# A change to a kernel

A Trainium2 kernel in raw Bass. Each change is traced through the code before it is run; then its result is given, and at the end why.

## The inputs

From the reference program:

~~~python
D_MODEL = 1024
BATCH = 1
SEQ = 256
DEPTH = 1
HEAD_DIM = 64
N_HEADS_MOBA = 8
N_HEADS_SB = 8
MOBA_WIDTH = N_HEADS_MOBA * HEAD_DIM
SB_WIDTH = N_HEADS_SB * HEAD_DIM
N_BRANCHES = 2
IN_WIDTH = 3 * MOBA_WIDTH + 3 * SB_WIDTH + N_BRANCHES * D_MODEL
MOBA_BLOCK = 256
MOBA_TOPK = 3
MOBA_Q_CHUNK = 16
SB_Q_BLOCK = 128
D_FF = 2816
CONV_WIDTH = 3
REL_BUCKETS = 32
REL_MAX_DIST = 128
NORM_EPS = 1e-6
NEG_INF = -1e30
DEPTH_2 = 2
GRID_W = 64
CTX_LEN = 256
EPS = 1e-6
A_WIDTH = D_MODEL // 2
A_CONV_W = 31
B_GROUPS = 4
B_WIDTH = D_MODEL // 2
B_GROUP_DIM = B_WIDTH // B_GROUPS
C_WIDTH = D_MODEL // 2
C_CONV_W = 3
N_Q_HEADS = (D_MODEL // 2) // HEAD_DIM
N_KV_HEADS = max(N_Q_HEADS // 4, 1)
Q_GROUP = N_Q_HEADS // N_KV_HEADS
ATT_WIDTH = N_Q_HEADS * HEAD_DIM
KV_WIDTH = N_KV_HEADS * HEAD_DIM
WINDOW = 128
BLOCK = 128
ROPE_BASE = 10000.0
NEG_INF_2 = -1e30
EVEN_IN = 3 * A_WIDTH + 2 * B_WIDTH
EVEN_MIX = A_WIDTH + B_WIDTH
ODD_MIX = C_WIDTH + ATT_WIDTH
def setup_inputs(seed=0):
    out = dict(first_inputs(seed))
    for name, value in second_inputs(seed + 1).items():
        if name != "x":
            out[name + "_2"] = value
    return out
def setup_inputs(seed=0):
    import zlib
    import numpy as np
    out = dict(_drawn_inputs(seed))
    spreads = {}
    factors = {'b_conv': 4.628,
     'ctx_2': 16.248,
     'c_ctx_2': 7.575,
     'e_norm_2': 8.0,
     'e_b_mod_2': 5.238,
     'e_a_conv_b_2': 8.0,
     'e_a_ln_g_2': 8.0,
     'e_a_ln_b_2': 8.0,
     'e_a_pw_b_2': 8.0,
     'o_norm_2': 7.673,
     'o_b_mod_2': 3.637,
     'o_sink_2': 8.0,
     'final_norm_2': 8.43}
    for name, (base, spread) in spreads.items():
        noise = np.random.default_rng([zlib.crc32(name.encode()), seed]).standard_normal(out[name].shape)
        drawn = base * np.exp(spread * noise) if base else spread * noise
        out[name] = __import__('jax').numpy.asarray(drawn.astype(out[name].dtype))
    for name, factor in factors.items():
        out[name] = (out[name] * factor).astype(out[name].dtype)
    return out
~~~

## The kernel

This version passes the check below. Parts that the changes do not touch are left out, as marked.

~~~python
import numpy as np
from contextlib import ExitStack
import concourse.bass as bass
from concourse import mybir
F32 = mybir.dt.float32
F32R = mybir.dt.float32r
BF16 = mybir.dt.bfloat16
ALU = mybir.AluOpType
ACT = mybir.ActivationFunctionType
AX_X = mybir.AxisListType.X
P = 128
T = 256
D = 1024
KT = D // P
HD = 64
NH = 8
FF_STEPS = 11
CHUNK = 2048
RAW = 4
SPL = 3
EPS = 1e-6
NEG = -1e30
BIG = 3.0e38
QK = 0.125
LIN_QKV, LIN_GATE, LIN_BR, LIN_OUT, LIN_FFN = 0, 12, 20, 24, 28
# ... lines 26 to 30 left out
N_LIN = LIN_OOUT + 4
W_PAIRS = 8
MOD_FIRST = 8
N_MOD = 48
LIN_OPEN = 1
# ... lines 36 to 47 left out
def stream_order():
    order = [("lin", 0)] + [("mod", m) for m in range(MOD_FIRST)]
# ... lines 50 to 56 stand in the diff
    for j in range(LIN_FFN + 1, LIN_EIN):
        n = int(j == LIN_FFN + 1 or j in [ffn_down(c) for c in range(FF_STEPS - 3)] or j in (ffn_up(10) + 1, ffn_down(10)))
        order += [("mod", m + k) for k in range(n)] + [("lin", j)]
# ... lines 60 to 67 left out
ORDER = stream_order()
RAW_OF_LIN = [0] * N_LIN
# ... lines 70 to 76 left out
VEC = {}
# ... lines 78 to 80 left out
    _at += _s
# ... lines 82 to 88 stand in the diff
    return 4 * m + 2 * t + v
def build(nc, xs_d, cond_d, vec_d, rel_d, w_d, fw_d, c0_d, c1_d, c2_d, c3_d, diff_d, out_d):
    ctx = ExitStack()
    with ctx:
        def sb(name, shape, dt=F32):
            return ctx.enter_context(nc.sbuf_tensor(name, shape, dt))
        sems = {}
        def sem(name):
            if name not in sems:
                sems[name] = ctx.enter_context(nc.semaphore(name))
            return sems[name]
# ... lines 100 to 102 left out
        h_hi = sb("h_hi", [P, KT, 2 * T], F32R)
        h_lo = sb("h_lo", [P, KT, 2 * T], F32R)
        g_hi = sb("g_hi", [P, 2, T], F32R)
        g_lo = sb("g_lo", [P, 2, T], F32R)
        xs = sb("xs", [P, KT, 2 * T])
        vec = sb("vec", [P, N_VEC])
        c0 = sb("c0", [P, N_C0])
        modv = sb("modv", [P, 4 * N_MOD])
        coef = sb("coef", [P, 48])
        small = sb("small", [P, 64])
        zeros = sb("zeros", [P, 512], BF16)
        rel = sb("rel", [33, 8])
        mask16 = sb("mask16", [P, 3 * P], BF16)
        consts = sb("consts", [P, 2048])
        cond = sb("cond", [P, 2, D])
# ... lines 118 to 125 stand in the diff
        onehot = gate[0:33, 2048:2432]
        urow = gate[0:8, 2432:2816]
        norm_tmp = att[:, 0:2048].rearrange("p (k n) -> p k n", n=T)
        gain_sq = arena[:, 4096:6144].rearrange("p (k n) -> p k n", n=T)
# ... lines 130 to 141 stand in the diff
        cg = arena[:, 3584:4096].rearrange("p (t n) -> p t n", n=T)
# ... lines 143 to 173 left out
        c3 = arena[:, 9472:9472 + N_C3]
# ... lines 175 to 181 stand in the diff
            return modv[:, mod_col(m, t, v):mod_col(m, t, v) + 1]
# ... lines 183 to 190 left out
        def halves(b):
            return b[:, 0:T], b[:, T:2 * T]
        def mod_row(base, v):
            return modv[:, 4 * base:4 * base + 16].rearrange("p (k v) -> p k v", v=2)[:, :, v]
        class Steps:
            def __init__(self, eng, name):
                self.eng, self.sem, self.base = eng, sem(name), 0
            def mark(self, ins):
                self.base += 1
                ins.then_inc(self.sem, 1)
            def value(self):
                return self.base
            def wait(self):
                self.eng.wait_ge(self.sem, self.value())
# ... lines 205 to 214 left out
        block = ctx.enter_context(nc.Block())
        @block.sync
        def _(sp):
            def load(r, slot, freed=None):
                if freed is not None:
# ... lines 220 to 233 stand in the diff
            sp.wait_ge(sem("stored"), 64)
# ... lines 235 to 246 stand in the diff
                nc.gpsimd.tensor_tensor(cv, cv, cg, ALU.mult).then_inc(sem("ffn_mult"), 1)
                pool.wait_ge(sem("g_hi_done"), c + 1)
                hi, lo = ffn_g(c)
                nc.gpsimd.tensor_tensor(lo, cv, hi.bitcast(F32), ALU.subtract).then_inc(sem("g_lo_done"), 1)
# ... lines 251 to 267 left out
            for g in range(4):
                pool.wait_ge(sem("y_b_raw"), g + 1)
                pool.wait_ge(sem("ein_evac"), 10)
                nc.gpsimd.tensor_tensor(y_b[:, g, :], y_b[:, g, :], sgate[:, 4 + g, :], ALU.mult).then_inc(sem("y_b"), 1)
        @block.scalar
        def _(act):
# ... lines 274 to 280 stand in the diff
            def split(j, slot=None, rslot=None, arrived=None):
                if isinstance(j, int):
                    if j >= N_LIN:
                        return
                    r = RAW_OF_LIN[j]
                    slot, rslot, arrived = j % SPL, r % RAW, 16 * (r // RAW + 1)
                act.wait_ge(sem(f"arrived{rslot}"), arrived)
                if not isinstance(j, int) or j >= SPL:
                    act.wait_ge(sem("lin_done"), LIN_OPEN + j - (SPL - 1))
                nc.scalar.copy(w_hi[:, slot, :], raw[:, rslot, :]).then_inc(sem("hi_done"), 1)
# ... lines 291 to 308 left out
            def shift_hi(name):
                n, s, _, (sh, v), before = NORMS[name]
                for k in range(KT):
                    act.wait_ge(sem("normed"), before + k + 1)
                    nc.scalar.activation(h_hi[:, k, s * T:(s + 1) * T], norm_tmp[:, k, :], ACT.Identity,
                                         bias=shift_col(sh, k, v), scale=1.0).then_inc(sem("norm_hi"), 1)
# ... lines 315 to 325 left out
            def load_trev(h):
                act.dma_start(trev[:, h % TREV, :], bass.AP(diff_d.tensor, 384 * h, [[1, P], [1, T]])
                              ).then_inc(sem(f"trev_loaded{h % TREV}"), 16)
            for h in range(TREV):
                load_trev(h)
# ... lines 331 to 333 left out
            for k in range(KT):
# ... lines 335 to 407 stand in the diff
            for i in range(4):
                split(LIN_BR + i + 2)
                if i == 0:
                    load_ln_exp()
                    act.wait_ge(sem("ctx_loaded"), 16)
# ... lines 413 to 427 left out
            def conv_first(which, dst, c, src=None):
                for t in range(2):
                    tile = 2 * c + t + (22 if which else 0)
                    nc.scalar.activation(dst[:, t, :], (src or bank[which])[:, t * T:(t + 1) * T], ACT.Identity,
                                         bias=col("b_conv", tile), scale=col("w_conv", 88 + tile)).then_inc(sem("tap2"), 1)
# ... lines 433 to 435 left out
                act.wait_ge(sem("lin_done"), LIN_OPEN + j + 1)
# ... lines 437 to 442 left out
                act.wait_ge(sem("lin_done"), LIN_OPEN + j + 1)
# ... lines 444 to 449 left out
                    act.wait_ge(sem("lin_done"), LIN_OPEN + ffn_down(c - 1) + 1)
                elif c == FF_STEPS - 1:
                    act.wait_ge(sem("lin_done"), LIN_OPEN + ffn_down(c - 2) + 1)
# ... lines 453 to 513 left out
                act.wait_ge(sem("lin_done"), LIN_OPEN + LIN_EIN + i + 1)
# ... lines 515 to 555 left out
            act.wait_ge(sem("lin_done"), LIN_OPEN + LIN_PW + 1)
# ... lines 557 to 577 left out
            for i in range(3):
# ... lines 579 to 581 left out
                act.wait_ge(sem("lin_done"), LIN_OPEN + j + 1)
                if i < 2:
                    nc.scalar.copy(q_raw[:, 512 * i:512 * (i + 1)], wide[:, i, :]).then_inc(sem("q_raw"), 1)
                else:
# ... lines 586 to 593 stand in the diff
                for b in range(2):
# ... lines 595 to 597 left out
                    nc.scalar.copy(w_pt[p % 2][b], bank[2 + b][:, :]).then_inc(sem("wpt_ready"), 1)
            def oin_evac(c):
                act.wait_ge(sem("lin_done"), LIN_OPEN + LIN_OIN + 3 + c + 1)
# ... lines 601 to 612 left out
            for p in range(W_PAIRS):
# ... lines 614 to 617 left out
                for b in range(2):
                    v = 2 * p + b
                    nc.scalar.activation(w_prob[p % 2][b], bank[b][:, :], ACT.Exp, bias=small[:, 16 + v:17 + v], scale=QK,
                                         accum_out=small[:, 32 + b:33 + b]).then_inc(sem("wexp"), 1)
# ... lines 622 to 650 left out
        def _(dve):
            me = Steps(dve, "dve_steps")
            def mod(m, rslot, arrived, j, slot, both=None):
                if both is None:
                    both = E_SC <= m < O_GT
                    vecs = ((0, cond_ada),) if m < E_SC else ((0, cond[:, 0, :]), (1, cond[:, 1, :]))[:1 + both]
                else:
                    vecs = ((0, cond[:, 0, :]), (1, cond[:, 1, :])) if both else ((0, cond_ada),)
                dve.wait_ge(sem(f"arrived{rslot}"), arrived)
                if not isinstance(j, int) or j >= SPL:
                    dve.wait_ge(sem("lin_done"), LIN_OPEN + j - (SPL - 1))
                if not isinstance(m, int) or m:
                    dve.wait_ge(sem("mod_done"), m)
                for v, c in vecs:
                    if v:
                        me.mark(last)
                        me.wait()
                    for t in range(2):
                        last = nc.vector.scalar_tensor_tensor(
                            w_lo[:, slot, D * t:D * (t + 1)], raw[:, rslot, D * t:D * (t + 1)], 1.0, c, ALU.mult, ALU.mult,
                            accum_out=modv[:, bass.ds(4 * m + 2 * t + v, 1)])
                last.then_inc(sem("mod_done"), 1)
            def mods_before(j):
                r, mods = RAW_OF_LIN[j] - 1, []
                while r > MOD_FIRST and ORDER[r][0] == "mod":
                    mods.insert(0, ORDER[r][1])
                    r -= 1
                return mods
            def mod_static(m, j):
                r = RAW_OF_MOD[m]
                mod(m, r % RAW, 16 * (r // RAW + 1), j, j % SPL)
            def split(j, slot=None, rslot=None, mod_before=None, done=0):
                if isinstance(j, int):
                    if j >= N_LIN:
                        return
                    slot, rslot = j % SPL, RAW_OF_LIN[j] % RAW
                if isinstance(j, int):
                    for mod_before in mods_before(j)[done:]:
                        mod_static(mod_before, j)
                    mod_before = (mods_before(j) or [None])[-1]
                if mod_before is not None:
                    dve.wait_ge(sem("mod_done"), mod_before + 1)
                dve.wait_ge(sem("hi_done"), j + 1)
                nc.vector.tensor_tensor(w_lo[:, slot, :], raw[:, rslot, :], w_hi[:, slot, :].bitcast(F32),
                                        ALU.subtract).then_inc(sem("lo_done"), 1)
# ... lines 696 to 701 left out
                dve.wait_ge(sem("mod_done"), m1)
# ... lines 703 to 731 left out
            for m in range(MOD_FIRST):
                mod(m, RAW_OF_MOD[m] % RAW, 16 * (RAW_OF_MOD[m] // RAW + 1), 1, 1)
            dve.wait_ge(sem("vec_loaded"), 16)
            mod_bias(0, 8)
# ... lines 736 to 793 stand in the diff
                if not two:
                    nc.vector.tensor_tensor(m, src, g, ALU.mult).then_inc(sem("br_evac"), 1)
# ... lines 796 to 808 left out
                    dve.wait_ge(sem("lin_done"), LIN_OPEN + LIN_OUT + i + 1)
# ... lines 810 to 814 left out
                        dve.wait_ge(sem("lin_done"), LIN_OPEN + LIN_OUT + 4)
# ... lines 816 to 819 left out
            def conv_taps(which, dst, c, src=None):
# ... lines 821 to 827 left out
                for t in range(2):
                    tile = 2 * c + t + (22 if which else 0)
                    ins = nc.vector.scalar_tensor_tensor(dst[:, t, 2:T], src[:, t * T:(t + 1) * T - 2],
# ... lines 831 to 859 left out
                        dve.wait_ge(sem("lin_done"), LIN_OPEN + LIN_EIN)
# ... lines 861 to 866 left out
            for i in range(10):
# ... lines 868 to 878 left out
                for t, k0, k1 in CONV_VECTOR.get(i, ()):
                    dve.wait_ge(sem("glu_done"), 1 if t == 0 else 2)
                    dve.wait_ge(sem("pads_set"), 2)
                    for k in range(k0, k1):
# ... lines 883 to 885 left out
                        else:
                            dve.wait_ge(sem("conv_tap"), taps)
                            ins = nc.vector.scalar_tensor_tensor(acc, src, col("a_conv_w", 4 * k + t), acc, ALU.mult, ALU.add)
# ... lines 889 to 906 left out
                    dve.wait_ge(sem("lin_done"), LIN_OPEN + LIN_PW + 1)
# ... lines 908 to 925 left out
                    dve.wait_ge(sem("lin_done"), LIN_OPEN + LIN_EOUT + i + 1)
# ... lines 927 to 937 left out
            dve.wait_ge(sem("lin_done"), LIN_OPEN + LIN_EOUT + 4)
# ... lines 939 to 980 left out
                    dve.wait_ge(sem("lin_done"), LIN_OPEN + LIN_OIN + 3 + c + 1)
# ... lines 982 to 1030 left out
                    dve.wait_ge(sem("lin_done"), LIN_OPEN + LIN_OOUT + i + 1)
# ... lines 1032 to 1036 left out
                        dve.wait_ge(sem("lin_done"), LIN_OPEN + LIN_OOUT + 4)
# ... lines 1038 to 1047 left out
        def _(pe):
# ... lines 1049 to 1058 left out
            def features(j, slot, outs, a, n, order=None, ready=None):
                pe.wait_ge(sem("lo_done"), j + 1)
                order = order or [(k, k) for k in range(KT)]
                for m in range(2):
                    for i, (k, hk) in enumerate(order):
                        if ready and m == 0:
                            ready(hk)
                        last = triple(outs[m], whl(slot, 256 * k + P * m, P), hhl(hk, a, n), i == 0, i == KT - 1)
                last.then_inc(sem("lin_done"), 1)
            def tokens(j, slot, outs, a):
                pe.wait_ge(sem("lo_done"), j + 1)
                for m in range(2):
                    for k in range(KT):
                        last = triple(outs[m], hhl(k, a + P * m, P), whl(slot, 256 * k, 256), k == 0, k == KT - 1)
                last.then_inc(sem("lin_done"), 1)
# ... lines 1074 to 1079 left out
                        last.then_inc(sem("lin_done"), LIN_OPEN)
                    if k == KT - 1:
                        last.then_inc(sem("sumsq"), 1)
            def staggered(j, first, second, ready):
# ... lines 1084 to 1091 left out
                                last.then_inc(sem("lin_done"), 1)
                for k in range(KT):
                    last = triple(second[1], whl((j + 1) % SPL, 256 * k + P, P), hhl(k, 0, T), k == 0, k == KT - 1)
                last.then_inc(sem("lin_done"), 1)
            def tile_ready(name):
                return lambda k: pe.wait_ge(sem("norm_lo"), NORMS[name][4] + k + 1)
            pe.wait_ge(sem("rel_loaded"), 32)
            pe.wait_ge(sem("rel_one"), 1)
# ... lines 1100 to 1116 stand in the diff
            def k_of(h, branch, a, b):
                t, p0 = h // 2, HD * (h % 2)
# ... lines 1119 to 1185 stand in the diff
                last.then_inc(sem("lin_done"), 1)
            pe.wait_ge(sem("gate_evac"), 8)
# ... lines 1188 to 1198 left out
                        last.then_inc(sem("lin_done"), 1)
# ... lines 1200 to 1212 left out
                    last.then_inc(sem("lin_done" if m else "out_half"), 1)
# ... lines 1214 to 1228 left out
                last.then_inc(sem("lin_done"), 1)
# ... lines 1230 to 1299 left out
                last.then_inc(sem("lin_done"), 1)
# ... lines 1301 to 1369 left out
            last.then_inc(sem("lin_done"), 1)
# ... lines 1371 to 1376 left out
            def odd_part(c, m):
# ... lines 1378 to 1386 left out
                for k in range(KT):
                    last = triple(wide[:, c % 2, m * T:(m + 1) * T], whl(j % SPL, 256 * k + P * m, P), hhl(k, 0, T),
                                  k == 0, k == KT - 1)
                if m:
                    last.then_inc(sem("lin_done"), 1)
            for m in range(2):
# ... lines 1393 to 1399 stand in the diff
                    pe.wait_ge(sem("wexp"), 3 * p - 1)
                q = slice(qt * P, (qt + 1) * P)
                keys = slice(P, 2 * P) if qt == 0 else slice(0, P)
# ... lines 1403 to 1419 left out
            def window_values(p):
                t, qt = p // 2, p % 2
# ... lines 1422 to 1458 left out
                last.then_inc(sem("lin_done"), 1)
# ... lines 1460 to 1464 left out
            for m in range(2):
# ... lines 1466 to 1469 left out
                last.then_inc(sem("lin_done" if m else "oout_half"), 1)
                sum_squares("last", range(6) if m == 0 else (6, 7))
def shape_constants():
    f = np.float32
# ... lines 1474 to 1485 stand in the diff
    large = 16 + (np.log(n_f / f(16)) / f(np.log(128 / 16)) * f(16)).astype(np.int32)
    bucket = np.where(n < 16, n, np.minimum(large, 31))
# ... lines 1488 to 1494 stand in the diff
    cos_l = (np.cos(ang) * scale).reshape(2, P, T).transpose(1, 0, 2).reshape(P, 512)
    sin_l = (-np.sin(ang) * scale).reshape(2, P, T).transpose(1, 0, 2).reshape(P, 512)
# ... lines 1497 to 1527 left out
    return np.concatenate([tiles(r) for r in m], 1)
# ... lines 1529 to 1533 left out
    xs = np.concatenate([x.T.reshape(8, P, T), cx.T.reshape(8, P, T)], 2).transpose(1, 0, 2)
    wi = a["w_in"][0]
    part = [wi[:, 512 * i:512 * (i + 1)] for i in range(6)] + [wi[:, 3072:]]
    lin = []
# ... lines 1538 to 1566 left out
    mod = sc_m + sh_m + gt_m + sh_f + sc_f + gt_f
# ... lines 1568 to 1574 left out
    bias = [ba[D:2 * D], ba[:D], ba[2 * D:3 * D], ba[3 * D:4 * D], ba[4 * D:5 * D], ba[5 * D:]]
    for b in (a["e_b_mod_2"][0], a["o_b_mod_2"][0]):
        bias += [b[D:2 * D], b[:D], b[2 * D:]]
    bias = np.repeat(tiles(np.concatenate(bias)), 2, axis=1)
# ... lines 1579 to 1586 left out
    c0, c1, c2, c3 = shape_constants()
# ... lines 1588 to 1597 left out
~~~

## The check

Each version is built for the chip and then run in the instruction-level simulator with its race detector on. The run must end, and the outputs must be finite and agree with the reference within bounds. A version can fail by a data race, a semaphore race, a deadlock, NaN or inf, wrong values, a read of memory that it has not written, or a refusal by the build. The simulator fills memory that was never written with NaN and refuses most reads of bytes that still belong to an earlier tile.

## Change 1, to the kernel above

~~~diff
--- before.py
+++ after.py
@@ -50,7 +50,7 @@
     m = MOD_FIRST
     for j in range(LIN_BR + 3):
         order += [("lin", j)] if j else []
-        n = int(j % 3 == 2) if j < LIN_GATE else 0 if j == LIN_GATE else 2 if j < LIN_BR - 1 else 1
+        n = int(j % 3 == 2 or j in (3, 6, 9)) if j < LIN_GATE else 0 if j == LIN_GATE else 2 if j in (LIN_GATE + 2, LIN_GATE + 4, LIN_GATE + 6) else 1
         order += [("mod", m + k) for k in range(n)]
         m += n
     order += [("lin", j) for j in range(LIN_BR + 3, LIN_FFN + 1)]
@@ -82,7 +82,7 @@
 N_VEC = _at
 C0 = {"ident": 0, "ones": 128}
 N_C0 = 256
-N_C1 = 1536
+N_C1 = 896
 N_C2 = 1280
 N_C3 = 896
 def mod_col(m, t, v):
@@ -118,8 +118,9 @@
         arena = sb("arena", [P, 10496])
         att = sb("att", [P, 7 * 384])
         rstd = sb("rstd", [P, 2 * T])
-        bank = [ctx.enter_context(nc.psum_tensor(f"bank{i}", [P, 512], F32)) for i in range(4)]
-        wide = ctx.enter_context(nc.psum_tensor("wide", [P, 4, 512], F32))
+        psum = ctx.enter_context(nc.psum_tensor("psum", [P, 8, 512], F32))
+        bank = [psum[:, i, :] for i in range(4)]
+        wide = psum[:, 4:8, :]
         proj = arena[:, 0:6144].rearrange("p (c n) -> p c n", n=512)
         gate = arena[:, 6144:10240]
         cond_ada = gate[:, 3072:4096]
@@ -130,12 +131,14 @@
         rstd2 = arena[:, 6144:6400]
         gain_col = small[:, 48:56]
         TREV = 3
-        trev = consts[:, 1152:1152 + TREV * T].rearrange("p (h n) -> p h n", n=T)
-        anti8, tri8, all8 = (consts[:, P * i:P * (i + 1)] for i in range(3))
-        past, bound = consts[:, 384:768], consts[:, 768:1152]
-        prob, sb_t, sb_r, sb_e = (att[:, 384 * i:384 * (i + 1)] for i in range(4))
-        pt = [att[:, 384 * 4:384 * 5], att[:, 384 * 5:384 * 6]]
-        aw = att[:, 384 * 6:384 * 7]
+        anti, tri, rest, past = (consts[:, P * i:P * (i + 1)] for i in range(4))
+        trev = consts[:, 512:512 + TREV * T].rearrange("p (h n) -> p h n", n=T)
+        scores, values = psum[:, 1:3, 0:384], bank[3]
+        prob, soft, pt = (att[:, 768 * i:768 * (i + 1)].rearrange("p (b n) -> p b n", b=2) for i in range(3))
+        aw = consts[:, 1280:2048].rearrange("p (b n) -> p b n", b=2)
+        BLOCKS = (slice(0, 128), slice(128, 384))
+        def exponents(p):
+            return wide[:, 2 * (p % 2):2 * (p % 2) + 2, 0:384]
         mix = arena[:, 0:2048]
         mix2 = arena[:, 2048:3072]
         cv = arena[:, 3072:3584].rearrange("p (t n) -> p t n", n=T)
@@ -175,7 +178,7 @@
         rope_cos, rope_sin, swap, band = c3[:, 0:256], c3[:, 256:512], c3[:, 512:640], c3[:, 640:896]
         w_prob = [[att[:, 1024 * n + 512 * b:1024 * n + 512 * (b + 1)] for b in range(2)] for n in range(2)]
         w_pt = [[consts[:, 1024 * n + 512 * b:1024 * n + 512 * (b + 1)] for b in range(2)] for n in range(2)]
-        ident16, band16 = mask16[:, 0:P], mask16[:, P:3 * P]
+        ident16, band16, past16 = mask16[:, 0:P], mask16[:, P:3 * P], mask16[:, P:2 * P]
         def col(name, i):
             return vec[:, bass.ds(VEC[name] + i, 1)]
         def modc(m, t, v=0):
@@ -220,14 +223,8 @@
                     sp.wait_ge(sem("lo_done" if freed[0] == "lin" else "mod_done"), freed[1] + 1)
                 src = w_d[bass.ds(r, 1), :, :].rearrange("a p n -> (a p) n")
                 sp.dma_start(raw[:, slot, :], src).then_inc(sem(f"arrived{slot}"), 16)
-            for r in range(MOD_FIRST + 4):
+            for r in range(len(ORDER)):
                 load(r, r % RAW, ORDER[r - RAW] if r >= RAW else None)
-            sp.wait_ge(sem("mod_done"), MOD_FIRST)
-            with sp.Fori(0, LIN_GATE // 3) as i:
-                for n in range(4):
-                    load(4 * i + MOD_FIRST + 4 + n, n, ("lin", 3 * i + n) if n < 3 else ("mod", i + MOD_FIRST))
-            for r in range(RAW_OF_LIN[LIN_GATE] + 4, len(ORDER)):
-                load(r, r % RAW, ORDER[r - RAW])
             for q in range(4):
                 sp.wait_ge(sem("last_done"), 2 * (q + 1))
                 sp.dma_start(out_d[:, 2 * q:2 * q + 2, :], xs[:, 2 * q:2 * q + 2, 0:T]).then_inc(sem("stored"), 16)
@@ -235,12 +232,6 @@
         @block.gpsimd
         def _(pool):
             pool.memset(zeros[:, :], 0.0).then_inc(sem("zeros_set"), 1)
-            for h in range(NH):
-                pool.wait_ge(sem("sb_ln"), h + 1)
-                pool.wait_ge(sem("sb_relu"), h + 1)
-                nc.gpsimd.tensor_tensor(sb_r, sb_r, sb_t, ALU.add).then_inc(sem("sb_sum"), 1)
-                pool.wait_ge(sem("sb_sum"), h + 1)
-                nc.gpsimd.tensor_tensor(sb_r, sb_r, past, ALU.mult).then_inc(sem("sb_kept"), 1)
             def product(c):
                 pool.wait_ge(sem("gelu_done"), c + 1)
                 pool.wait_ge(sem("value_conv"), c + 1)
@@ -274,7 +265,7 @@
             me = Steps(act, "act_steps")
             act.dma_start(cond_ada, bass.AP(cond_d.tensor, 0, [[0, P], [1, D]])).then_inc(sem("cond_ada_loaded"), 16)
             act.dma_start(rel[0:32, :], rel_d).then_inc(sem("rel_loaded"), 16)
-            act.dma_start(onehot, c1_d[0:33, 1152:1536]).then_inc(sem("rel_loaded"), 16)
+            act.dma_start(onehot, c1_d[0:33, 512:896]).then_inc(sem("rel_loaded"), 16)
             act.dma_start(xs[:, :, 0:T], xs_d[:, :, 0:T]).then_inc(sem("x_loaded"), 16)
             act.dma_start(c0[:, :], c0_d).then_inc(sem("c0_loaded"), 16)
             act.dma_start(vec[:, :], vec_d).then_inc(sem("vec_loaded"), 16)
@@ -335,73 +326,84 @@
                 square("mix", k)
             rstd_of("mix")
             shift_hi("mix")
-            act.dma_start(consts[:, 0:1152], c1_d[:, 0:1152]).then_inc(sem("c1_loaded"), 16)
+            act.dma_start(consts[:, 0:512], c1_d[:, 0:512]).then_inc(sem("c1_loaded"), 16)
             split(1)
-            with act.Fori(0, 2) as i:
-                for n in range(6):
-                    j = 6 * i + n
-                    r_ahead = MOD_FIRST + 4 * ((n + 2) // 3) + (n + 2) % 3
-                    split(j + 2, (n + 2) % SPL, r_ahead % RAW, 32 * i + 16 * (r_ahead // RAW + 1))
-                    act.wait_ge(sem("lin_done"), LIN_OPEN + j + 1)
-                    nc.scalar.copy(proj[:, bass.ds(j, 1), :].rearrange("p a n -> p (a n)"),
-                                   bank[n % 2][:, :]).then_inc(sem("proj_evac"), 1)
             act.dma_start(cond.rearrange("p v n -> p (v n)"),
                           bass.AP(cond_d.tensor, D, [[0, P], [1, 2 * D]])).then_inc(sem("cond_loaded"), 16)
-            act.dma_start(xs[:, :, T:2 * T], xs_d[:, :, T:2 * T]).then_inc(sem("ctx_loaded"), 16)
-            for h in range(NH + 1):
-                j = LIN_GATE + h
-                if h == 3:
+            for j in range(LIN_GATE):
+                split(j + 2)
+                if j == 6:
                     act.wait_ge(sem("cond_loaded"), 16)
                     nc.scalar.activation(cond[:, :, :], cond[:, :, :], ACT.Silu).then_inc(sem("cond_ready"), 1)
                     load_ln_exp()
-                if h < NH:
-                    act.wait_ge(sem("qk_done"), h + 1)
-                    if h + TREV < NH:
-                        load_trev(h + TREV)
-                    if h:
-                        act.wait_ge(sem("sb_sum"), h)
-                    me.mark(nc.scalar.activation(sb_t, wide[:, 2, 0:384], ACT.Abs))
-                    abs_done = me.value()
-                if h:
-                    act.wait_ge(sem("pt_done"), h)
-                    if h >= 3:
-                        act.wait_ge(sem("pv_done"), h - 2)
-                    nc.scalar.copy(pt[(h - 1) % 2], wide[:, 1, 0:384]).then_inc(sem("pt_ready"), 1)
-                if h >= 3 and h % 2:
-                    pair_hi = (h - 3) // 2
-                    act.wait_ge(sem("pv_done"), h - 1)
-                    nc.scalar.copy(h_hi[:, pair_hi::4, T:2 * T],
-                                   wide[:, 3, :].rearrange("p (a n) -> p a n", a=2)).then_inc(sem("att_hi"), 1)
-                if h < NH:
-                    act.wait_ge(sem("neg_max"), h + 1)
-                    for qt, (a, b) in enumerate(((0, 128), (128, 384))):
-                        nc.scalar.activation(prob[:, a:b], wide[:, 0, a:b], ACT.Exp, bias=small[:, 2 + qt:3 + qt], scale=QK,
-                                             accum_out=small[:, 4 + qt:5 + qt]).then_inc(sem("exp_done"), 1)
-                    act.wait_ge(me.sem, abs_done)
-                    me.mark(nc.scalar.activation(sb_t, sb_t, ACT.Exp, scale=-QK))
-                if h:
-                    act.wait_ge(sem("sb_min"), h)
-                    if h >= 2:
-                        act.wait_ge(sem("pv_done"), h - 1)
-                    nc.scalar.activation(aw, sb_e, ACT.Exp, scale=QK).then_inc(sem("aw_ready"), 1)
-                if h < NH:
-                    me.wait()
-                    nc.scalar.activation(sb_t, sb_t, ACT.Ln, bias=1.0).then_inc(sem("sb_ln"), 1)
-                    if h:
-                        act.wait_ge(sem("e_done"), h)
-                    nc.scalar.activation(sb_r, wide[:, 2, 0:384], ACT.Relu, scale=QK).then_inc(sem("sb_relu"), 1)
-                    split(j + 2)
-                if h < NH:
-                    act.wait_ge(sem("lin_done"), LIN_OPEN + j + 1)
-                    nc.scalar.copy(gate[:, 512 * h:512 * (h + 1)], bank[j % 2][:, :]).then_inc(sem("gate_evac"), 1)
-            act.wait_ge(sem("pv_done"), NH)
-            nc.scalar.copy(h_hi[:, 3::4, T:2 * T], wide[:, 3, :].rearrange("p (a n) -> p a n", a=2)).then_inc(sem("att_hi"), 1)
+                if j == 7:
+                    act.wait_ge(sem("c0_loaded"), 16)
+                    act.wait_ge(sem("c1_loaded"), 16)
+                    nc.scalar.copy(ident16, c0[:, C0["ident"]:C0["ident"] + P]).then_inc(sem("mask16_set"), 1)
+                    nc.scalar.copy(past16, past).then_inc(sem("mask16_set"), 1)
+                act.wait_ge(sem("lin_done"), LIN_OPEN + j + 1)
+                nc.scalar.activation(proj[:, j, :], bank[j % 2][:, :], ACT.Copy,
+                                     scale=QK if j % 6 < 2 else 1.0).then_inc(sem("proj_evac"), 1)
+            act.dma_start(xs[:, :, T:2 * T], xs_d[:, :, T:2 * T]).then_inc(sem("ctx_loaded"), 16)
+            def probabilities(p):
+                act.wait_ge(sem("neg_max"), 2 * p + 2)
+                for b in range(2):
+                    for n, block in enumerate(BLOCKS):
+                        c = 2 * n + b
+                        nc.scalar.activation(prob[:, b, block], scores[:, b, block], ACT.Exp, bias=small[:, c:c + 1],
+                                             accum_out=small[:, 4 + c:5 + c]).then_inc(sem("exp_done"), 1)
+            def transposed_out(p):
+                act.wait_ge(sem("pt_done"), p + 1)
+                if p:
+                    act.wait_ge(sem("pv_moba"), p)
+                nc.scalar.copy(pt, scores).then_inc(sem("pt_ready"), 1)
+            def softplus(p):
+                act.wait_ge(sem("z_done"), p + 1)
+                if p:
+                    act.wait_ge(sem("e_done"), p)
+                me.mark(nc.scalar.activation(soft, exponents(p), ACT.Abs))
+                me.wait()
+                me.mark(nc.scalar.activation(soft, soft, ACT.Exp, scale=-1.0))
+                me.wait()
+                nc.scalar.activation(soft, soft, ACT.Ln, bias=1.0).then_inc(sem("soft_ln"), 1)
+            def weights_out(p):
+                act.wait_ge(sem("e_done"), p + 1)
+                if p:
+                    act.wait_ge(sem("pv_stick"), p)
+                nc.scalar.activation(aw, exponents(p), ACT.Exp).then_inc(sem("aw_ready"), 1)
+            def attention_hi(p):
+                act.wait_ge(sem("pv_stick"), p + 1)
+                nc.scalar.copy(h_hi[:, p::4, T:2 * T], values.rearrange("p (a n) -> p a n", a=2)).then_inc(sem("att_hi"), 1)
+            for h in range(NH):
+                j, p = LIN_GATE + h, h // 2
+                for n in (2 * p + 1 + TREV, 2 * p + 2 + TREV) if h % 2 == 0 else ():
+                    if n - 1 < NH:
+                        act.wait_ge(sem("scores_done"), p + 1)
+                        load_trev(n - 1)
+                if h % 2 == 0:
+                    probabilities(p)
+                    if p:
+                        weights_out(p - 1)
+                else:
+                    transposed_out(p)
+                    if p:
+                        attention_hi(p - 1)
+                    softplus(p)
+                split(j + 2)
+                act.wait_ge(sem("lin_done"), LIN_OPEN + j + 1)
+                nc.scalar.copy(gate[:, 512 * h:512 * (h + 1)], bank[0]).then_inc(sem("gate_evac"), 1)
+            act.wait_ge(sem("pv_moba"), 4)
+            nc.scalar.copy(h_hi[:, 3, T:2 * T], values[:, 0:T]).then_inc(sem("att_hi"), 1)
+            weights_out(3)
             act.wait_ge(sem("gate_evac"), NH)
-            nc.scalar.activation(gate, gate, ACT.Sigmoid).then_inc(sem("gates_ready"), 1)
-            act.wait_ge(sem("e_done"), NH)
-            act.wait_ge(sem("qk_done"), NH)
-            act.wait_ge(sem("sb_kept"), NH)
-            act.wait_ge(sem("sb_min"), NH)
+            for n in range(2):
+                for two in range(2):
+                    g = gate[:, 2048 * two + 1024 * n:2048 * two + 1024 * (n + 1)]
+                    nc.scalar.activation(g, g, ACT.Sigmoid).then_inc(sem("gates_ready"), 1)
+                    if n == 0 and two == 0:
+                        act.wait_ge(sem("pv_stick"), 4)
+                        nc.scalar.copy(h_hi[:, 7, T:2 * T], values[:, T:2 * T]).then_inc(sem("att_hi"), 1)
+            act.wait_ge(sem("pv_stick"), 4)
             act.dma_start(consts[:, 0:1024], c2_d[:, 0:1024]).then_inc(sem("c2_loaded"), 16)
             act.dma_start(dft_d, c2_d[:, 1024:1280]).then_inc(sem("c2_loaded"), 16)
             act.dma_start(fw, fw_d).then_inc(sem("c2_loaded"), 16)
@@ -586,8 +588,6 @@
                     nc.scalar.copy(k_raw, wide[:, 2, 0:T]).then_inc(sem("q_raw"), 1)
                     nc.scalar.copy(k_all[:, T:2 * T], wide[:, 2, T:2 * T]).then_inc(sem("kv_evac"), 1)
                     nc.scalar.copy(v_tok, wide[:, 3, :].rearrange("p (t n) -> p t n", n=P)).then_inc(sem("kv_evac"), 1)
-            act.wait_ge(sem("c0_loaded"), 16)
-            nc.scalar.copy(ident16, c0[:, C0["ident"]:C0["ident"] + P]).then_inc(sem("mask16_set"), 1)
             act.wait_ge(sem("c3_loaded"), 16)
             nc.scalar.copy(band16, band).then_inc(sem("mask16_set"), 1)
             def window_pt(p):
@@ -736,58 +736,58 @@
             coefficients(0, "g_mix", mod_row(ADA_SC_M, 0))
             norm("mix", 1)
             split(1)
-            with dve.Fori(0, 2) as i:
-                for n in range(6):
-                    j = 6 * i + n + 2
-                    r = MOD_FIRST + 4 * ((n + 2) // 3) + (n + 2) % 3
-                    m = None
-                    if (n + 2) % 3 == 0:
-                        m = 2 * i + MOD_FIRST + (n + 2) // 3 - 1
-                        mod(m, (r - 1) % RAW, 32 * i + 16 * ((r - 1) // RAW + 1), j, (n + 2) % SPL, False)
-                    split(j, (n + 2) % SPL, r % RAW, m)
-            for h in range(NH + 1):
-                j = LIN_GATE + h
+            for j in range(LIN_GATE):
+                split(j + 2)
+            def negative_max(p):
+                dve.wait_ge(sem("scores_done"), p + 1)
+                for n, block in enumerate(BLOCKS):
+                    nc.vector.reduce_max(small[:, 2 * n:2 * n + 2], scores[:, :, block], AX_X,
+                                         negate=True).then_inc(sem("neg_max"), 1)
+            def normalise(p):
+                dve.wait_ge(sem("exp_done"), 4 * p + 4)
+                me.mark(nc.vector.reciprocal(small[:, 8:12], small[:, 4:8]))
+                me.wait()
+                for b in range(2):
+                    for n, block in enumerate(BLOCKS):
+                        c = 8 + 2 * n + b
+                        nc.vector.tensor_scalar(prob[:, b, block], prob[:, b, block], small[:, c:c + 1], None,
+                                                ALU.mult).then_inc(sem("prob_ready"), 1)
+            def attention_lo(p):
+                dve.wait_ge(sem("att_hi"), p + 1)
+                nc.vector.tensor_tensor(h_lo[:, p::4, T:2 * T], values.rearrange("p (a n) -> p a n", a=2),
+                                        h_hi[:, p::4, T:2 * T].bitcast(F32), ALU.subtract).then_inc(sem("att_lo"), 1)
+            def last_attention_lo(two):
+                dve.wait_ge(sem("att_hi"), 4 + two)
+                nc.vector.tensor_tensor(h_lo[:, 3 + 4 * two, T:2 * T], values[:, T * two:T * (two + 1)],
+                                        h_hi[:, 3 + 4 * two, T:2 * T].bitcast(F32), ALU.subtract).then_inc(sem("att_lo"), 1)
+            for h in range(NH):
+                j, p = LIN_GATE + h, h // 2
                 if h == 4:
                     dve.wait_ge(sem("cond_ready"), 1)
-                if h < NH:
-                    dve.wait_ge(sem("qk_done"), h + 1)
-                    me.mark(nc.vector.reduce_max(small[:, 0:1], wide[:, 0, 0:128], AX_X, negate=True))
-                    me.mark(nc.vector.reduce_max(small[:, 1:2], wide[:, 0, 128:384], AX_X, negate=True))
-                    me.wait()
-                    nc.vector.tensor_scalar(small[:, 2:4], small[:, 0:2], QK, None, ALU.mult).then_inc(sem("neg_max"), 1)
-                if h:
-                    dve.wait_ge(sem("e_done"), h)
-                    if h >= 2:
-                        dve.wait_ge(sem("aw_ready"), h - 1)
-                    nc.vector.tensor_tensor(sb_e, bank[2][:, 0:384], bound, ALU.min).then_inc(sem("sb_min"), 1)
-                if h >= 3 and h % 2:
-                    pair = (h - 3) // 2
-                    dve.wait_ge(sem("att_hi"), pair + 1)
-                    nc.vector.tensor_tensor(h_lo[:, pair::4, T:2 * T], wide[:, 3, :].rearrange("p (a n) -> p a n", a=2),
-                                            h_hi[:, pair::4, T:2 * T].bitcast(F32), ALU.subtract).then_inc(sem("att_lo"), 1)
-                if h == NH:
-                    break
-                mods = mods_before(j + 2)
-                for m in mods[:1]:
-                    mod_static(m, j + 2)
-                dve.wait_ge(sem("exp_done"), 2 * h + 2)
-                me.mark(nc.vector.reciprocal(small[:, 6:8], small[:, 4:6]))
-                me.wait()
-                me.mark(nc.vector.tensor_scalar(prob[:, 0:128], prob[:, 0:128], small[:, 6:7], None, ALU.mult))
-                nc.vector.tensor_scalar(prob[:, 128:384], prob[:, 128:384], small[:, 7:8], None,
-                                        ALU.mult).then_inc(sem("prob_ready"), 1)
-                split(j + 2, done=1)
-            dve.wait_ge(sem("att_hi"), 4)
-            nc.vector.tensor_tensor(h_lo[:, 3::4, T:2 * T], wide[:, 3, :].rearrange("p (a n) -> p a n", a=2),
-                                    h_hi[:, 3::4, T:2 * T].bitcast(F32), ALU.subtract).then_inc(sem("att_lo"), 1)
+                if h % 2 == 0:
+                    negative_max(p)
+                    for m in mods_before(j + 2)[:1]:
+                        mod_static(m, j + 2)
+                    normalise(p)
+                    split(j + 2, done=1)
+                else:
+                    if p:
+                        attention_lo(p - 1)
+                    for m in mods_before(j + 2)[:1]:
+                        mod_static(m, j + 2)
+                    dve.wait_ge(sem("soft_ln"), p + 1)
+                    nc.vector.scalar_tensor_tensor(soft, exponents(p), 0.0, soft, ALU.max, ALU.add).then_inc(sem("soft_ready"), 1)
+                    split(j + 2, done=1)
+            last_attention_lo(0)
             mod_bias(8, 20)
             coefficients(8, "g_ffn", mod_row(ADA_SC_F, 0))
             for i in range(4):
                 split(LIN_BR + i + 2)
                 n, two = i // 2, i % 2
+                if i == 0:
+                    last_attention_lo(1)
                 dve.wait_ge(sem("lin_done"), LIN_OPEN + LIN_BR + i + 1)
-                if i == 0:
-                    dve.wait_ge(sem("gates_ready"), 1)
+                dve.wait_ge(sem("gates_ready"), i + 1)
                 src = wide[:, 2 * two:2 * two + 2, :].rearrange("p b n -> p (b n)")
                 g = gate[:, 2048 * two + 1024 * n:2048 * two + 1024 * (n + 1)]
                 m = mix[:, 1024 * n:1024 * (n + 1)]
@@ -1100,17 +1100,13 @@
             mm(bank[3][0:8, 0:384], rel[:, :], onehot, start=True, stop=True).then_inc(sem("bias_row"), 1)
             pe.wait_ge(sem("c0_loaded"), 16)
             sum_squares("mix")
-            def qkv_step(i, n):
-                j = 6 * i + n
-                if not isinstance(i, int) or j >= 2:
+            for j in range(LIN_GATE):
+                if j >= 2:
                     pe.wait_ge(sem("proj_evac"), j - 1)
-                if n < 4:
-                    features(j, n % SPL, halves(bank[n % 2]), 0, T, ready=tile_ready("mix") if j == 0 else None)
+                if j % 6 < 4:
+                    features(j, j % SPL, halves(bank[j % 2]), 0, T, ready=tile_ready("mix") if j == 0 else None)
                 else:
-                    tokens(j, n % SPL, halves(bank[n % 2]), 0)
-            for i in range(2):
-                for n in range(6):
-                    qkv_step(i, n)
+                    tokens(j, j % SPL, halves(bank[j % 2]), 0)
             def q_of(h, branch, a, b):
                 t, p0 = h // 2, HD * (h % 2)
                 return proj[p0:p0 + HD, 6 * branch + t // 2, (t % 2) * T + a:(t % 2) * T + b]
@@ -1119,67 +1115,87 @@
                 return proj[p0:p0 + HD, 6 * branch + 2 + t // 2, (t % 2) * T + a:(t % 2) * T + b]
             def v_of(h, branch, m):
                 return proj[:, 6 * branch + 4 + h // 4, m * T + (h % 4) * HD:m * T + (h % 4 + 1) * HD]
-            def weighted_values(h):
-                pe.wait_ge(sem("pt_ready"), h + 1)
-                pe.wait_ge(sem("aw_ready"), h + 1)
-                if h >= 2 and h % 2 == 0:
-                    pe.wait_ge(sem("att_lo"), h // 2)
-                p0 = HD * (h % 2)
-                for branch, w in ((0, pt[h % 2]), (1, aw)):
-                    c = branch * T
-                    mm(wide[p0:p0 + HD, 3, c:c + T], v_of(h, branch, 0), w[:, 0:T], start=True, stop=False)
-                    last = mm(wide[p0:p0 + HD, 3, c + P:c + T], v_of(h, branch, 1), w[:, T:T + P], start=False, stop=True)
-                last.then_inc(sem("pv_done"), 1)
+            def moba_scores(p):
+                if p:
+                    pe.wait_ge(sem("pt_ready"), p)
+                for block, rows, keys in ((BLOCKS[0], (0, 128), (0, 128)), (BLOCKS[1], (128, 256), (0, 256))):
+                    for b in range(2):
+                        mm(scores[:, b, block], q_of(2 * p + b, 0, *rows), k_of(2 * p + b, 0, *keys), start=block is BLOCKS[0],
+                           stop=False, skip_group_check=True)
+                for b in range(2):
+                    h = 2 * p + b
+                    pe.wait_ge(sem(f"trev_loaded{h % TREV}"), 16 * (h // TREV + 1))
+                    mm(scores[:, b, BLOCKS[0]], anti, trev[:, h % TREV, 128:256], start=False, stop=False, skip_group_check=True)
+                    last = mm(scores[:, b, BLOCKS[1]], anti, trev[:, h % TREV, :], start=False, stop=True, skip_group_check=True)
+                last.then_inc(sem("scores_done"), 1)
+            def stick_scores(p):
+                if p >= 2:
+                    pe.wait_ge(sem("aw_ready"), p - 1)
+                z = exponents(p)
+                for keys, queries, out in ((0, 0, slice(0, 256)), (128, 128, slice(256, 384))):
+                    for b in range(2):
+                        mm(z[:, b, out], k_of(2 * p + b, 1, keys, keys + 128), q_of(2 * p + b, 1, queries, 256), start=keys == 0,
+                           stop=False, skip_group_check=True)
+                for b in range(2):
+                    for c in (0, 256):
+                        last = mm(z[:, b, c:c + P], ident16, past16, start=False, stop=True, skip_group_check=True)
+                last.then_inc(sem("z_done"), 1)
+            def transposed_probs(p):
+                pe.wait_ge(sem("prob_ready"), 4 * p + 4)
+                for b in range(2):
+                    for c in range(3):
+                        last = nc.tensor.transpose(scores[:, b, P * c:P * (c + 1)], prob[:, b, P * c:P * (c + 1)], ident)
+                last.then_inc(sem("pt_done"), 1)
+            def stick_exponents(p):
+                pe.wait_ge(sem("soft_ready"), p + 1)
+                z = exponents(p)
+                for b in range(2):
+                    mm(z[:, b, 0:256], tri, soft[:, b, 0:256], start=False, stop=True, skip_group_check=True)
+                    mm(z[:, b, 256:384], tri, soft[:, b, 256:384], start=False, stop=True, skip_group_check=True)
+                for b in range(2):
+                    last = mm(z[:, b, 128:256], rest, soft[:, b, 256:384], start=False, stop=True, skip_group_check=True)
+                last.then_inc(sem("e_done"), 1)
+            def weighted_values(p, branch):
+                w = aw if branch else pt
+                pe.wait_ge(sem("aw_ready" if branch else "pt_ready"), p + 1)
+                if p and not branch:
+                    pe.wait_ge(sem("att_lo"), p)
+                c = branch * T
+                for out, m, part in ((slice(c, c + T), 0, slice(0, T)), (slice(c + P, c + T), 1, slice(T, T + P))):
+                    for b in range(2):
+                        last = mm(values[HD * b:HD * (b + 1), out], v_of(2 * p + b, branch, m), w[:, b, part], start=m == 0,
+                                  stop=m == 1)
+                last.then_inc(sem("pv_stick" if branch else "pv_moba"), 1)
             pe.wait_ge(sem("proj_evac"), 12)
             pe.wait_ge(sem("c1_loaded"), 16)
-            def transposed_probs(h):
-                pe.wait_ge(sem("prob_ready"), h + 1)
+            pe.wait_ge(sem("mask16_set"), 2)
+            for h in range(NH):
+                j, p = LIN_GATE + h, h // 2
+                if h % 2 == 0:
+                    if p:
+                        weighted_values(p - 1, 0)
+                    moba_scores(p)
+                    if p:
+                        stick_exponents(p - 1)
+                else:
+                    transposed_probs(p)
+                    if p:
+                        weighted_values(p - 1, 1)
+                    stick_scores(p)
                 if h:
-                    pe.wait_ge(sem("pt_ready"), h)
-                nc.tensor.transpose(wide[:, 1, 0:128], prob[:, 0:128], ident)
-                nc.tensor.transpose(wide[:, 1, 128:256], prob[:, 128:256], ident)
-                nc.tensor.transpose(wide[:, 1, 256:384], prob[:, 256:384], ident).then_inc(sem("pt_done"), 1)
-            def stick_exponents(h):
-                pe.wait_ge(sem("sb_kept"), h + 1)
-                if h:
-                    pe.wait_ge(sem("sb_min"), h)
-                e = bank[2]
-                mm(e[:, 0:256], k_of(h, 1, 0, 128), q_of(h, 1, 0, 256), start=True, stop=False)
-                mm(e[:, 0:256], tri8, sb_r[:, 0:256], start=False, stop=False)
-                mm(e[:, 128:256], all8, sb_r[:, 256:384], start=False, stop=True)
-                mm(e[:, 256:384], k_of(h, 1, 128, 256), q_of(h, 1, 128, 256), start=True, stop=False)
-                mm(e[:, 256:384], tri8, sb_r[:, 256:384], start=False, stop=True).then_inc(sem("e_done"), 1)
-            for h in range(NH + 1):
-                if h < NH:
-                    pe.wait_ge(sem(f"trev_loaded{h % TREV}"), 16 * (h // TREV + 1))
-                    if h:
-                        pe.wait_ge(sem("exp_done"), 2 * h)
-                        pe.wait_ge(sem("sb_relu"), h)
-                    mm(wide[:, 0, 0:128], q_of(h, 0, 0, 128), k_of(h, 0, 0, 128), start=True, stop=False)
-                    mm(wide[:, 0, 0:128], anti8, trev[:, h % TREV, 128:256], start=False, stop=True)
-                    mm(wide[:, 0, 128:384], q_of(h, 0, 128, 256), k_of(h, 0, 0, 256), start=True, stop=False)
-                    mm(wide[:, 0, 128:384], anti8, trev[:, h % TREV, :], start=False, stop=True)
-                    mm(wide[:, 2, 0:256], k_of(h, 1, 0, 128), q_of(h, 1, 0, 256), start=True, stop=True)
-                    mm(wide[:, 2, 256:384], k_of(h, 1, 128, 256), q_of(h, 1, 128, 256), start=True,
-                       stop=True).then_inc(sem("qk_done"), 1)
-                if h:
-                    transposed_probs(h - 1)
-                    stick_exponents(h - 1)
-                if h < NH:
-                    if h >= 2:
-                        pe.wait_ge(sem("gate_evac"), h - 1)
-                    j = LIN_GATE + h
-                    features(j, j % SPL, halves(bank[j % 2]), 0, T)
-                if h:
-                    weighted_values(h - 1)
+                    pe.wait_ge(sem("gate_evac"), h)
+                features(j, j % SPL, halves(bank[0]), 0, T)
+            weighted_values(3, 0)
+            stick_exponents(3)
             for i in range(4):
                 j = LIN_BR + i
                 pe.wait_ge(sem("lo_done"), j + 1)
-                if i == 0:
-                    pe.wait_ge(sem("att_lo"), 4)
+                pe.wait_ge(sem("att_lo"), 5 if i % 2 else 4)
                 if i >= 2:
                     pe.wait_ge(sem("br_evac"), i - 1)
                 for m in range(4):
+                    if i == 0 and m == 3:
+                        weighted_values(3, 1)
                     out = wide[:, 2 * (i % 2) + m // 2, (m % 2) * T:(m % 2 + 1) * T]
                     for k in range(4):
                         last = triple(out, whl(j % SPL, 512 * k + P * m, P), hhl(4 * (i % 2) + k, T, T), k == 0, k == 3)
@@ -1393,7 +1409,7 @@
                 odd_part(0, m)
             pe.wait_ge(sem("roped"), 2)
             pe.wait_ge(sem("kv_evac"), 2)
-            pe.wait_ge(sem("mask16_set"), 2)
+            pe.wait_ge(sem("mask16_set"), 3)
             def window_scores(p):
                 t, qt = p // 2, p % 2
                 if p:
@@ -1474,12 +1490,10 @@
     i, j = np.meshgrid(np.arange(P), np.arange(P), indexing="ij")
     c0 = np.concatenate([np.eye(P), np.ones((P, P))], 1).astype(f)
     c1 = np.zeros((P, N_C1), f)
-    c1[:, 0:128] = 8.0 * (i + j == P - 1)
-    c1[:, 128:256] = -8.0 * (i >= j)
-    c1[:, 256:384] = -8.0
-    past = np.concatenate([i < j, np.ones((P, P), bool), i < j], 1)
-    c1[:, 384:768] = past
-    c1[:, 768:1152] = np.where(past, BIG, NEG)
+    c1[:, 0:128] = i + j == P - 1
+    c1[:, 128:256] = -1.0 * (i >= j)
+    c1[:, 256:384] = -1.0
+    c1[:, 384:512] = np.where(i < j, 0.0, NEG)
     dist = 255 - np.arange(383)
     n = np.maximum(dist, 0)
     n_f = np.maximum(n, 16).astype(f)
@@ -1488,7 +1502,7 @@
     hot = np.zeros((33, 384), f)
     hot[:32, :383] = (np.arange(32)[:, None] == bucket[None, :]) & (dist >= 0)[None, :]
     hot[32, :383] = np.where(dist >= 0, 0.0, NEG)
-    c1[0:33, 1152:1536] = hot
+    c1[0:33, 512:896] = hot
     l = np.arange(T)
     ang = 2 * np.pi * (np.outer(l, l) % T) / T
     scale = 1.0 / np.sqrt(T * P)
~~~

### Trace

1. Hunks, in order.
 - `stream_order`: mod placement before `LIN_BR + 3`.
 - `N_C1` 1536 → 896; c1 holds `anti`, `tri`, `rest`, `past` in 0:512 and the one-hot in 512:896.
 - PSUM becomes one 8-bank tensor. `scores` = banks 1 and 2, `values` = bank 3, `exponents(p)` = banks 4,5 or 6,7.
 - `att` holds `prob`, `soft`, `pt`; `consts` holds `trev` (512:1280) and `aw` (1280:2048).
 - `past16` shares bytes with `band16`.
 - SP loads are unrolled; the Pool per-head work goes.
 - ACT, DVE and PE attention works on head pairs; `small` 0:12; semaphores `scores_done`, `z_done`, `soft_ln`, `soft_ready`, `pv_moba`, `pv_stick`, `gates_ready` to 4, `mask16_set` to 3.
 - Constants lose the factor 8; q is scaled by `QK` on evacuation.

2. Mod count. Old: 4 (j<12), 12 (13..18), 1 (19), 3 (20..22) = 20. New: j in 2,3,5,6,8,9,11 gives 7; 14,16,18 give 6; 13,15,17,19 give 4; 20..22 give 3, again 20. The next mod is 28 both times, so later numbering is unchanged. DVE takes `mods_before(j)` and then lin j, which is ORDER's order, so a ring of 4 with `ORDER[r - RAW]` waits only on earlier items.

3. `cond_ada` is `gate[:, 3072:4096]`, overwritten by the gate copy of h=6. Ada weights are 6*1024/256 = 24 mods, which fits `m < E_SC` at 24. Placed mods: 8..20 through lin 16, 21 after 17, 22 and 23 after 18, 24 after 19. Mods 22, 23 run at DVE h=5. Can ACT copy h=6 first? `lin_done` for j=18 needs only `split(18)`, DVE h=4, so it does not order this. But ACT h=6 first runs `probabilities(3)`, waiting `neg_max` 8, issued by DVE after `split(19)`, which itself waits `mod_done` 24. Ordered. Mod 24, the first using `cond`, comes after the `cond_ready` wait at h=4.

4. Accumulation bits, `scores`. Per bank b: block 0 with start=True clears the whole bank's bits and writes 0:128; block 1 with start=False finds clear bits and overwrites 128:384; the `anti` products add. The PSUM page of the Trainium skill gives this as a working idiom. `z`: 0:256 start, 256:384 overwrites, `past16` adds at 0:128 and 256:384. Until `stick_exponents(p)`, PE writes banks 0, 1, 2, 3 only, so the bits of z survive and tri/rest add. K=64 row tiles alternate b and bank together, so adjacent instructions from different row tiles go to different banks.

5. `values`, bank 3. Branch 0 starts over 0:256 on quadrants of b, then adds on 128:256. Branch 1 starts later and clears only bits of finished columns. Outputs b=0 and b=1 lie in different quadrants.

6. Values of the sums. `tri` is -(k>=m) and `rest` is -1 from columns 256:384 into 128:256, the later keys of queries 128..255. Masked z is about -1e30: Abs, then Exp(-1e30)=0, Ln(1)=0, max(z,0)=0, so soft is 0; exp of the final exponent is 0. The middle block needs no mask. q scaling covers j = 0, 1, 6, 7, which are `q_of` tiles 0,1 and 6,7. `neg_max` column 2n+b matches bias column c=2n+b; sums at 4+c, reciprocals at 8+c.

7. Bank sharing, trips p=0,1,3. `moba_scores(p)` waits `pt_ready` p, so ACT's copy is over. `transposed_probs` waits `prob_ready` 4p+4, behind `exp_done` 4p+4. `stick_scores(p)` reuses a pair after `aw_ready` p-1. `features` in bank 0 waits `gate_evac` h; at h=0 `proj_evac` 12 covers it. `weighted_values(p,0)` waits `att_lo` p, so both readers of bank 3 have finished. DVE's z read follows `soft_ln`, and PE's write follows `soft_ready`.

8. SBUF reuse. `prob` p is rewritten after `pt_done` p, waited on in `transposed_out(p-1)`. `pt` waits `pv_moba` p, `aw` waits `pv_stick` p, `soft` waits `e_done` p. `aw` does not meet `trev`. In-place soft ops have `me.wait()` between them.

9. `trev`. p=0 loads heads 3,4 (slots 0,1, held by heads 0,1); p=1 loads 5,6 (slots 2,0, held by 2,3); p=2 loads 7 (slot 1, head 4). Each follows `scores_done` p+1. Head 3 waits 32 on slot 0; head 7 waits 48 on slot 1. Counts match.

10. The tail. Could the delayed `weighted_values(3, 1)` write bank 3 while `values[:, 0:T]` is read? PE has waited `att_lo` 4, which comes from `last_attention_lo(0)` after `att_hi` 4, so both reads are over. Its `aw_ready` 4 also frees banks 6,7 before i=1. i=0 writes banks 4,5, freed by `aw_ready` 3 (waited at h=7). i=1 waits `att_lo` 5. The mix write over proj tiles 0..3 does not touch the stick v in tiles 10,11.

11. Cycle at the tail? DVE i=0 `split(22)` needs ACT's `split(22)`, behind `pv_stick` 4. PE reaches `weighted_values(3,1)` with `lo_done` 21, `att_lo` 4 and `aw_ready` 4, none needing split 22. Raw for lin 22 is freed by lin 20. Then `last_attention_lo(1)` gives 5 and PE i=1 goes on. Sigmoid order (n,two) matches `i + 1`.

12. Mid-loop cycle? Odd h: PE transposes, stick values, z; ACT transposed out, attention hi, softplus; DVE attention lo, mod, soft. `aw_ready` p comes from ACT's even trip, and that trip's `e_done` p needs `soft_ready` p from the earlier odd trip. The mod waits for `lin_done` of j-1 only. No cycle.

13. Masks and DMA. `past16` is set before `mask16_set` 2; `band16` overwrites it long after z, and PE then waits 3. The c2 load waits `pv_stick` 4, after PE's last use of anti, tri, rest, trev and aw.

14. Operand rules. Every DVE instruction has one PSUM tensor input; PSUM totals 8 banks as before; transposes stay fp32. The body of `mm`, which takes `skip_group_check`, and other users of `small` 8:12 are left out and cannot be tested.

15. The riskiest new access is the late bank 3 write of `weighted_values(3, 1)`, closed by the `att_lo` 4 wait; next is the `cond_ada` reuse, closed by `neg_max` 8 behind `mod_done` 24. No fault was found, so the forecast is a pass.

Verdict before the run: it passes the check (chance of passing: 80 in 100).

### Result

The version passed the check. It also gave the right result on a Trainium2 chip.

## Why change 1 passed

A near version failed with a data race:

~~~text
RaceCondition: Single-core race (core 0)
WRITE(arena) without proper synchronization with prior op READ(arena) which is DVE instruction #122, but this WRITE is only synchronized with DVE instructions through #113.
Prior Instruction I-2021 : DVE TensorScalarPtr out=[dt.float32r@w_lo_set+5120:[[6144, 128], [1, 1024]], dt.float32@modv_set+94:[[192, 128], [1, 1]]] in=[dt.float32@raw_set+7168:[[8192, 128], [1, 1024]], 1, dt.float32@arena_set+9216:[[10496, 128], [1, 1024]]] op0=AluOpType.mult reverse0=False op1=AluOpType.mult reverse1=False apply_transpose=False is_tensor_scalar_addr=False is_scalar_tensor_tensor=True is_tensor_tensor_scan=False negate_second_output=False  update:S[mod_done]++1
[cut]
~~~

From that version to this one:

~~~diff
--- before.py
+++ after.py
@@ -51,5 +51,5 @@
     for j in range(LIN_BR + 3):
         order += [("lin", j)] if j else []
-        n = int(j % 3 == 2) if j < LIN_GATE else 0 if j == LIN_GATE else 1 if j in (LIN_GATE + 1, LIN_GATE + 3) or j > LIN_BR else 2
+        n = int(j % 3 == 2 or j in (3, 6, 9)) if j < LIN_GATE else 0 if j == LIN_GATE else 2 if j in (LIN_GATE + 2, LIN_GATE + 4, LIN_GATE + 6) else 1
         order += [("mod", m + k) for k in range(n)]
         m += n
~~~

`cond_ada` is `gate[:, 3072:4096]`, and ACT's gate copy at h=6 writes `gate` 3072:3584. The early mods read those bytes on DVE, so each must finish before that copy.

In this version the changed `n =` line puts mods 22 and 23 after lin 18. DVE therefore runs them at h=5, before and inside `split(19)`, whose `dve.wait_ge(sem("mod_done"), mod_before + 1)` waits for 24. Only then does h=6 issue `negative_max(3)`. ACT's `act.wait_ge(sem("neg_max"), 2 * p + 2)` needs 8 and comes before its h=6 copy, which orders every `cond_ada` read before the write.

The near version's line put 22 and 23 after lin 19. They ran at h=6, behind `negative_max(3)`, with 23 inside the later `split(20)`. The message's read fits this: `modv_set+94` is 4*23+2, `w_lo_set+5120` is slot 2 (j=20), and `arena_set+9216` is `gate` column 3072. Only DVE work through #113 was ordered, while the read is #122. The cut message does not name the write; likely it is the h=6 gate copy.

The rule comes from the message: a write needs synchronization with the prior read. The placement comes from the code.

The trace in hindsight. Step 3 decided it, with the right cause.

- Step 3, "needs only `split(18)`", is false: PE's h=6 work before that product also waits `soft_ready` 3, which DVE issues after mod 22. Mod 23 is still not covered.
- Step 12, "waits for `lin_done` of j-1 only", is false: `mod` also waits `arrived` and `mod_done`.
- Step 14, "Every DVE instruction has one PSUM tensor input", is false: `normalise`, `mod` and `split` have none; the new ones have at most one.

The other counts hold. Step 14 left `mm` and other users of `small` 8:12 open; step 3 took `E_SC` as 24 from a left-out line. The simulator pass settles these for its run, and the separate chip run gave the right result.

To carry over. When streamed work is rescheduled and one of its operands shares bytes with a later output buffer, find the last read of that operand in the new order. Check that its completion precedes the semaphore the overwriting engine waits on.
